# A change to a kernel

A Trainium2 kernel in raw Bass. Each change is traced through the code before it is run; then its result is given, and at the end why.

## The inputs

From the reference program:

~~~python
D_MODEL = 1024
BATCH = 1
SEQ = 128
DEPTH = 2
DEC_BATCH = 1
DEC_SEQ = 512
PAST_LEN = 128
GRID_W = 64
ROPE_BASE = 10000.0
EPS = 1e-6
Q_BLOCK = 128
H_M = 4
DK_M = 64
DV_M = 128
MLSTM_CHUNK = 64
F_BIAS = 3.0
H_A = 8
Q_RANK = 384
KV_RANK = 256
NOPE_A = 64
ROPE_A = 32
V_A = 64
H_D = 4
DK_D = 64
DV_D = 128
D_FF = 4 * D_MODEL
IN_SPLITS = (H_M * DK_M, H_M * DK_M, H_M * DV_M, H_M * DV_M, 4 * H_M,
             Q_RANK, KV_RANK, ROPE_A,
             H_D * 2 * DK_D, H_D * 2 * DK_D, H_D * DV_D,
             3 * D_MODEL)
IN_COLS = (2 * H_M * DK_M + 2 * H_M * DV_M + 4 * H_M + Q_RANK + KV_RANK + ROPE_A
           + 4 * H_D * DK_D + H_D * DV_D + 3 * D_MODEL)
kernel_name = "hybrid_mlstm_mla_diffattn_dit_step"
~~~

The reference program's inputs, by name, type and shape:

~~~text
x_prompt: float32 [1, 128, 1024]
x_sample: float32 [1, 512, 1024]
c: float32 [1, 1024]
cache_mla_ckv: float32 [1, 2, 128, 256]
cache_mla_krope: float32 [1, 2, 128, 32]
cache_diff_k: float32 [1, 2, 128, 4, 128]
cache_diff_v: float32 [1, 2, 128, 4, 128]
state_mlstm_C: float32 [1, 2, 2, 4, 64, 128]
state_mlstm_n: float32 [1, 2, 2, 4, 64]
state_mlstm_m: float32 [1, 2, 2, 4]
c_ctx: float32 [1024]
w_mod: float32 [2, 1024, 6144]
b_mod: float32 [2, 6144]
norm1_g: float32 [2, 1024]
w_in: float32 [2, 1024, 6832]
mlstm_gate_b: float32 [2, 16]
mlstm_norm_g: float32 [2, 512]
mla_q_norm_g: float32 [2, 384]
mla_w_q_up: float32 [2, 384, 768]
mla_kv_norm_g: float32 [2, 256]
mla_w_kv_up: float32 [2, 256, 1024]
diff_lambda: float32 [2, 4, 64]
diff_norm_g: float32 [2, 512]
w_br_mlstm: float32 [2, 512, 1024]
w_br_mla: float32 [2, 512, 1024]
w_br_diff: float32 [2, 512, 1024]
w_out: float32 [2, 1024, 1024]
norm2_g: float32 [2, 1024]
w_ff1: float32 [2, 1024, 4096]
w_ff2: float32 [2, 4096, 1024]
final_norm_g: float32 [1024]
~~~

## The kernel

This version passes the check below. Parts that the changes do not touch are left out, as marked.

~~~python
import math
from contextlib import ExitStack
import numpy as np
import concourse.bass as bass
from concourse import mybir
D = 1024
CTX, LAT, PAST = 128, 512, 128
DEPTH = 2
T = CTX + LAT
TK = T + PAST
HALF = T // 2
P = 128
KD = D // P
H_M, DK_M, DV_M = 4, 64, 128
H_A, NOPE, ROPE, V_A = 8, 64, 32, 64
Q_RANK, KV_RANK = 384, 256
KQ, KKV = Q_RANK // P, KV_RANK // P
# ... lines 18 to 25 left out
BLK = 1024
# ... lines 27 to 36 left out
RAW, SPLIT = 4, 2
# ... lines 38 to 53 left out
ORDER = ring_order()
PLACE = {block: place for place, block in enumerate(ORDER)}
assert len(PLACE) == DEPTH * (DENSE + MOD_BLOCKS) - MOD_A
USE_ORDER = [("norm1", 1), ("mv", 2), ("mg", 1), ("mq", 2), ("mk", 2), ("mo", 1), ("bc", 3), ("mo", 1), ("bc", 3),
# ... lines 58 to 64 stand in the diff
    USES += _n
USE["dk"] = USE["dq"][4:]
# ... lines 67 to 77 stand in the diff
    FIRST_SQ[_name] = SQUARES
    SQUARES += _n
FIRST_SQ_USED, SQ_USED = {}, 0
for _name, _n in SQ_STAGES:
    FIRST_SQ_USED[FIRST_SQ[_name]] = SQ_USED
    SQ_USED += _n - 1 if _name != "dn" else 0
NORMS = {"norm1": 0, "kn": 1, "qn": 2, "dn": 3, "norm2": 7}
N_NORMS = 8
SOURCES = {"dn": 0, "norm2": 4, "norm1": 12}
N_SOURCES = 20
def _columns(parts):
    at, out = 0, {}
# ... lines 90 to 96 left out
CONST, CONST_W = _columns([("ones", P), ("ident", P), ("eps", 1), ("cos_d", LAT), ("sin_d", LAT), ("cos_a", LAT), ("sin_a", LAT), ("mask_f", P),
                           ("mask_b", P), ("row_sel", UNITS * P)])
EARLY = CONST["eps"][1]
# ... lines 100 to 106 left out
LATE = 4
# ... lines 108 to 120 left out
def trunk(nc, xT, condT, consts, small_d, past_d, first_d, w_d, yT, o_ckv, o_kr, o_dk, o_dv, o_C, o_m):
# ... lines 122 to 124 left out
    with ctx:
        base = [(nc.sbuf_base + 63) // 64 * 64]
        def at(name, shape, offset, dt=f32):
            return nc.alloc_sbuf_tensor_at(name, shape, dt, offset=offset)
# ... lines 129 to 132 left out
        def sem(name):
            return ctx.enter_context(nc.semaphore(name))
        x = sb("x", [P, KD, T])
        act_hi, act_lo = sb("act_hi", [P, KD, T], f32r), sb("act_lo", [P, KD, T], f32r)
        raw = sb("raw", [P, RAW, BLK])
# ... lines 138 to 141 left out
        cst = sb("cst", [P, CONST_W])
        small = sb("small", [P, SMALL_W])
        cond = sb("cond", [P, KD, 32])
        mods = sb("mods", [P, DEPTH, 48, 2])
        scale1, scale2 = sb("scale1", [P, KD, 2]), sb("scale2", [P, KD, 2])
        cols = sb("cols", [P, 32])
        mod_row = sb("mod_row", [P, 2, 256])
        rs = sb("rs", [P, T])
        sq = sb("sq", [P, 2, T])
        t1, t2 = sb("t1", [P, T]), sq[:, 1, :]
        stage = sb("stage", [P, 2, T])
        A0 = base[0]
# ... lines 154 to 168 left out
        rms = at("rms", [P, H_M, 5], A0 + 73728)
        q_a, o_a = at("q_a", [96, H_A, T], A0), at("o_a", [P, 4, T], A0)
        k_a = at("k_a", [96, H_A, TK], A0 + 20480)
        qn_hi, qn_lo = at("qn_hi", [P, KQ, T], A0 + 20480, f32r), at("qn_lo", [P, KQ, T], A0 + 28160, f32r)
        acq = at("acq", [P, KQ, T], A0 + 35840)
        oa_hi, oa_lo = at("oa_hi", [P, 4, T], A0 + 50176, f32r), at("oa_lo", [P, 4, T], A0 + 60416, f32r)
        v_a, ckv = at("v_a", [P, 6, 512], A0 + 45056), at("ckv", [P, KKV, TK], A0 + 45056)
        ckv_hi, ckv_lo = at("ckv_hi", [P, KKV, TK], A0 + 57344, f32r), at("ckv_lo", [P, KKV, TK], A0 + 63488, f32r)
        prob_a = at("prob_a", [P, 2, T], A0 + 57344)
        probT_a = at("probT_a", [P, 4, 5, P], A0 + 62464)
        q_d, k_d = at("q_d", [P, 4, T], A0), at("k_d", [P, 4, TK], A0 + 10240)
        v_d = at("v_d", [P, 6, 512], A0 + 22528)
# ... lines 181 to 187 stand in the diff
        one = [last_two[:, b, :] for b in range(2)]
        def c_(name, rows_=slice(0, P)):
            return cst[rows_, CONST[name][0]:CONST[name][1]]
        def s_(name, rows_=slice(0, P)):
# ... lines 192 to 197 left out
            return (two, last_two)[n % 2][:, :, 0:3 * (DV_M + 1)].rearrange("p b (s e) -> p b s e", e=DV_M + 1)
        def num_slot(n, i):
            return slots(n)[:, i // 3, i % 3, :]
        def tokens(i):
# ... lines 202 to 207 stand in the diff
        split_ready, block_used = sem("split_ready"), sem("block_used")
        ready, free = [sem("ready_a"), sem("ready_b")], [sem("free_a"), sem("free_b")]
        cond_loaded = sem("cond_loaded")
        x_loaded, cst_loaded, small_loaded = sem("x_loaded"), sem("cst_loaded"), sem("small_loaded")
# ... lines 212 to 221 left out
        rs_ready, rs_used = sem("rs_ready"), sem("rs_used")
        whole, hi_done, lo_done = sem("whole"), sem("hi_done"), sem("lo_done")
        src_ready = sem("src_ready")
# ... lines 225 to 233 left out
        gate_ready, y_done = sem("gate_ready"), sem("y_done")
        past_loaded = sem("past_loaded")
        raw_kept, roped = sem("raw_kept"), sem("roped")
        kv_norm_done, k_rope_done, kn_copied = sem("kv_norm_done"), sem("k_rope_done"), sem("kn_copied")
# ... lines 238 to 244 stand in the diff
        lam_sums, lam_exps = sem("lam_sums"), sem("lam_exps")
        def buf(i):
            return big[i % 2], i % 2, i // 2
        def wait_free(pe, l, i, more=0):
            pe.wait_ge(free[i % 2], l * (USES // 2) + more + i // 2 + 1)
        def wait_ready(e, l, i, more=0):
            e.wait_ge(ready[i % 2], l * (USES // 2) + more + i // 2 + 1)
        def halves(t, n=HALF):
            return t[:, :, 0:n]
        def two_parts(ap, n=HALF):
            return ap.rearrange("p (a t) -> p a t", t=n)
        PARTS = [(0, 0, 0, CTX), (1, 0, CTX, HALF), (1, 1, 0, HALF)]
        GROUPS = [(0, 0, CTX), (1, CTX, T)]
        def prob_tile(prob, maps, i, m):
            return prob[:, maps * (i % 3) + m, :] if i % 3 < 2 else (t1, rs)[m]
# ... lines 260 to 264 left out
            return (0, CTX) if t == LATE else (CTX + P * t, CTX + P * t + P)
        block = ctx.enter_context(nc.Block())
        @block.sync
# ... lines 268 to 274 stand in the diff
                        sp.wait_ge(mod_block_used, of * MOD_BLOCKS + index + 1)
                    else:
                        sp.wait_ge(split_ready, of * DENSE + index + 1)
                sp.dma_start(raw[:, place % RAW, :], w_d[place]).then_inc(raw_loaded[place % RAW], 16)
            for k in range(KD):
                sp.wait_ge(y_final, k + 1)
                sp.dma_start(yT[:, k, :], x[:, k, :]).then_inc(stored, 16)
            sp.wait_ge(stored, 16 * KD)
        @block.gpsimd
        def _(pool):
# ... lines 285 to 293 left out
            def weighted_queries(l, g):
                pool.wait_ge(inter_ready, l * 4 + g + 1)
                nc.gpsimd.tensor_tensor(stage[:, g % 2, 0:LAT], stage[:, g % 2, 0:LAT], qm[:, g // 2, CTX:T],
                                        ALU.mult).then_inc(qw_ready, 1)
            def before_split(l, block):
                if block == FIRST_BLOCK["mo"] + 3:
                    pool.wait_ge(cst_loaded, 16)
# ... lines 301 to 307 left out
            for l in range(DEPTH):
                for block in range(DENSE):
                    before_split(l, block)
                    place, to = PLACE["dense", l, block], block % SPLIT
                    slot = place % RAW
                    pool.wait_ge(raw_loaded[slot], 16 * (place // RAW + 1))
                    if l * DENSE + block >= SPLIT:
                        pool.wait_ge(block_used, l * DENSE + block)
                    nc.gpsimd.tensor_tensor(w_hi[:, to, :], raw[:, slot, :],
                                            ones[:, 0:1].to_broadcast([P, BLK]), ALU.mult)
                    pool.drain()
                    nc.gpsimd.tensor_tensor(w_lo[:, to, :], raw[:, slot, :], w_hi[:, to, :].bitcast(f32),
                                            ALU.subtract).then_inc(split_ready, 1)
        @block.tensor
        def _(pe):
# ... lines 323 to 329 stand in the diff
                    slot, col = (first_block + b) % SPLIT, P * q
                    if q == 0:
                        block_start(l, first_block + b)
                    t, _, _ = buf(uses[m])
                    if k == 0:
                        wait_free(pe, l, uses[m])
# ... lines 336 to 344 stand in the diff
                        mm(ps, wh, al, start=False, stop=False)
                        last = mm(ps, wl, ah, start=False, stop=k == nk - 1)
                    if k == nk - 1:
                        last.then_inc(ready[uses[m] % 2], 1)
            def project_tokens(l, uses, first_block, arrived=None):
                wait_free(pe, l, uses[0])
                wait_free(pe, l, uses[1])
                outs = [big[0][:, 0, :], big[0][:, 1, :], big[1][:, 0, :], big[1][:, 1, :], two[:, 0, :]]
                for b in range(4):
                    block_start(l, first_block + b)
                    slot = (first_block + b) % SPLIT
                    if arrived is not None:
                        pe.wait_ge(lo_done, arrived(2 * b + 1))
                    for t in range(5):
                        for kk in range(2):
                            k = 2 * b + kk
                            wh, wl = w_hi[:, slot, 512 * kk:512 * kk + 512], w_lo[:, slot, 512 * kk:512 * kk + 512]
                            ah, al = act_hi[:, k, P * t:P * t + P], act_lo[:, k, P * t:P * t + P]
# ... lines 363 to 369 left out
            def sums(l, use, first_sq, n, gathered=None, off=0):
                wait_free(pe, l, use, off)
                t, b, _ = buf(use)
                for k in range(n) if gathered is None else (0, n - 1):
                    src = sq[:, k % 2, :]
                    if gathered is not None and k == 0:
                        src = t1
                        pe.wait_ge(gather_done, l * 2 + gathered)
                    else:
                        pe.wait_ge(sq_ready, l * SQUARES + first_sq + k + 1)
                    for h in range(2):
                        last = mm(t[:, h, 0:HALF], ones, src[:, h * HALF:(h + 1) * HALF], start=k == 0, stop=k == n - 1)
                    if k == n - 1:
                        last.then_inc(ready[b], 1)
                    elif gathered is None:
                        last.then_inc(sq_used, 1)
            def head_sums(l, name, heads):
                for h in heads:
                    n = h
                    pe.wait_ge(sq_ready, l * SQUARES + FIRST_SQ[name] + h + 1)
# ... lines 390 to 402 left out
            def mod_block(l, n, out):
# ... lines 404 to 407 left out
                else:
                    place = PLACE["mod", l, n]
                    pe.wait_ge(raw_loaded[place % RAW], 16 * (place // RAW + 1))
# ... lines 411 to 445 left out
            def merge(l, name, o_hi, o_lo, split_name, gate_hook=None, pair_hook=None):
                for p in range(4):
# ... lines 448 to 454 left out
                    project(l, USE[name][4 * p + 2:], place_in(FIRST_BLOCK, name, 3 * p + 2),
                            2, 4, o_hi, o_lo,
                            arrived=(lambda k: l * SPLITS + FIRST_SPLIT[split_name] + k + 1) if p == 0 else None)
                    if pair_hook:
                        pair_hook(p)
            def attend(l, name, maps, side, unit0, set0, q_of, k_of, v_of, heads, prob, probT, beside=None):
                units = attention_units(heads, side)
                def scores(i):
# ... lines 463 to 467 left out
                    for m in range(maps):
                        use = USE[name][maps * i + m]
                        wait_free(pe, l, use)
                        ps, b, _ = buf(use)
# ... lines 472 to 517 left out
            for l in range(DEPTH):
# ... lines 519 to 652 left out
                project(l, USE["qup"], FIRST_BLOCK["qup"], 8, KQ, qn_hi, qn_lo,
                        arrived=lambda k: l * SPLITS + FIRST_SPLIT["q"] + k + 1)
                project(l, USE["kr"], FIRST_BLOCK["kr"], 1, KD, act_hi, act_lo)
                project(l, USE["kvn"], FIRST_BLOCK["kvn"], 4, KKV, ckv_hi, ckv_lo, n=TK // 2,
                        arrived=lambda k: l * SPLITS + FIRST_SPLIT["kv"] + k + 1)
                block_start(l, FIRST_BLOCK["kvv"])
                slot = FIRST_BLOCK["kvv"] % SPLIT
                for i in range(3):
                    use = USE["kvv"][i]
                    wait_free(pe, l, use)
                    ps, b, _ = buf(use)
                    for tt in range(2):
                        t = 2 * i + tt
                        for kk in range(KKV):
                            wh, wl = w_hi[:, slot, 512 * kk:512 * kk + 512], w_lo[:, slot, 512 * kk:512 * kk + 512]
                            ah, al = ckv_hi[:, kk, P * t:P * t + P], ckv_lo[:, kk, P * t:P * t + P]
# ... lines 669 to 693 left out
                    if p == 0:
                        pe.wait_ge(o_copied, l * 16 + 16)
                    head_sums(l, "dn", (p,))
                merge(l, "merge_a", oa_hi, oa_lo, "oa", None, behind_pair_a)
# ... lines 698 to 710 stand in the diff
                                    if m == 8 else None)
            sums(DEPTH, 0, 0, KD, 1)
        @block.scalar
        def _(act):
            f = nc.scalar.activation
            def squares(l, first_sq, tiles, sources_wait=True, only=None):
                for k, ap in enumerate(tiles):
                    if only is not None and k not in only:
                        continue
                    if sources_wait is not None:
                        act.wait_ge(src_ready, sources_wait(k))
                    if k >= 2:
                        act.wait_ge(sq_used, l * SQ_USED + FIRST_SQ_USED[first_sq] + k - 1)
                    f(sq[:, k % 2, :], ap, ACT.Square).then_inc(sq_ready, 1)
            def inverse_root(l, use, norm, n):
                t, b, _ = buf(use)
                act.wait_ge(rs_used, l * N_NORMS + norm + 1)
                wait_ready(act, l, use)
                f(two_parts(rs[:, :]), halves(t), ACT.Ln, bias=eps, scale=1.0 / n).then_inc(free[b], 1)
                act.drain()
                f(rs[:, :], rs[:, :], ACT.Exp, scale=-0.5).then_inc(rs_ready, 1)
            def small_root(l, t, norm, n):
                act.wait_ge(rs_used, l * N_NORMS + norm + 1)
                act.wait_ge(small_sum, l * 2 + norm - NORMS["kn"] + 1)
                f(two_parts(rs[:, :]), halves(t), ACT.Ln, bias=eps, scale=1.0 / n)
                act.drain()
                f(rs[:, :], rs[:, :], ACT.Exp, scale=-0.5).then_inc(rs_ready, 1)
            def head_square(l, name, tiles, h):
                act.wait_ge(src_ready, l * N_SOURCES + SOURCES[name] + h + 1)
                f(sq[:, h % 2, :], tiles[:, h, :], ACT.Square).then_inc(sq_ready, 1)
            def head_root(l, name, h):
                act.wait_ge(rs_used, l * N_NORMS + NORMS[name] + h + 1)
                act.wait_ge(head_sum, l * 4 + h + 1)
                f(two_parts(rs[:, :]), halves((two, last_two)[h % 2]), ACT.Ln, bias=eps, scale=1.0 / P)\
                    .then_inc(head_sum_free, 1)
# ... lines 746 to 756 stand in the diff
                wait_ready(act, l, use)
                act.wait_ge(y_done, l * 24 + first_gate + m + 1)
                t, b, _ = buf(use)
                f(two_parts(stage[:, m % 2, :]), halves(t), ACT.Tanh, scale=0.5).then_inc(free[b], 1)
# ... lines 761 to 766 left out
            def attend(l, name, maps, side, unit0, set0, heads, prob, probT, exp0, beside=None):
                units = attention_units(heads, side)
                def exps(i):
# ... lines 770 to 772 left out
                    for m in range(maps):
                        use = USE[name][maps * i + m]
                        ps, b, _ = buf(use)
# ... lines 776 to 782 left out
                        f(out, src, ACT.Exp, bias=neg_max[:, col:col + 1],
                          accum_out=row_sum[:, col:col + 1]).then_inc(free[b], 1)
                        act.drain().then_inc(exped, 1)
                def copyT(i):
# ... lines 787 to 791 left out
                    f(probT[:, i % (2 * side), :, :].rearrange("p c q -> p (c q)")[:, 0:n],
                      two[:, :, :].rearrange("p a c -> p (a c)")[:, 0:n], ACT.Copy).then_inc(pT_copied, 1)
# ... lines 794 to 808 left out
            def keep_row(l, c, src):
# ... lines 810 to 813 left out
                f(mod_row[:, q % 2, :], src, ACT.Copy).then_inc(row_copied, 1)
            def rows_beside(l):
                def hook(i):
                    if i % 10 == 8:
                        keep_row(l, 2 + i // 10, one[1][:, 256:512])
# ... lines 819 to 825 stand in the diff
                    last.then_inc(hi_done, 1)
            x_tiles = [x[:, k, :] for k in range(KD)]
            act.dma_start(cond[:, :, :], condT).then_inc(cond_loaded, 16)
# ... lines 829 to 835 stand in the diff
            act.wait_ge(early_loaded, 16)
            act.wait_ge(x_loaded, 16)
            act.wait_ge(silu_done, 1)
            for l in range(DEPTH):
                if l == 0:
# ... lines 841 to 846 stand in the diff
                shifted_hi(l, "h1", 0)
                if l == 0:
                    lambda_exps(0)
                wait_ready(act, l, USE["mv"][0])
                wait_ready(act, l, USE["mv"][1])
                for b in range(2):
                    f(vm[:, 2 * b:2 * b + 2, :, 0:DV_M], big[b][:, :, :].rearrange("p a (h e) -> p a h e", e=DV_M),
                      ACT.Copy).then_inc(free[b], 1)
                f(vm[:, 4, :, 0:DV_M], two[:, 0, :].rearrange("p (h e) -> p h e", e=DV_M), ACT.Copy).then_inc(vm_ready, 1)
# ... lines 856 to 860 left out
                f(rows[5][:, :], rows[5][:, :], ACT.Ln, bias=ones[0:ROWS, 0:1]).then_inc(soft_rows, 1)
                for m in range(2):
                    wait_ready(act, l, USE["mq"][m])
                    t, b, _ = buf(USE["mq"][m])
                    f(two_parts(qm[:, m, :]), halves(t), ACT.Copy, scale=DK_M ** -0.5).then_inc(free[b], 1)
                for m in range(2):
                    wait_ready(act, l, USE["mk"][m])
                    t, b, _ = buf(USE["mk"][m])
                    f(two_parts(km[:, m, :]), halves(t), ACT.Copy).then_inc(free[b], 1)
                act.drain().then_inc(qk_ready, 1)
                def output_gate(m):
                    wait_ready(act, l, USE["mo"][m])
                    t, b, _ = buf(USE["mo"][m])
                    f(two_parts(mo_th[:, m, :]), halves(t), ACT.Tanh, scale=0.5).then_inc(free[b], 1)
# ... lines 875 to 877 left out
                def weights_of_state(g):
# ... lines 879 to 882 left out
                    for n in (2 * g, 2 * g + 1):
                        _, d, h, _, par = unit(n)
                        r = slice(par, par + 64)
                        last = f(stage[r, g % 2, 0:LAT], bc_all[r, H_M * d + h, CTX:T], ACT.Exp,
                                 bias=s_("m0", r)[:, H_M * d + h:H_M * d + h + 1])
                    last.then_inc(inter_ready, 1)
                def exps(g):
                    d = g % 2
                    for j in key_tiles(d):
                        for n in (2 * g, 2 * g + 1):
# ... lines 893 to 896 left out
                            bias = acol[:, 0 if j == LATE else j + 1, row:row + 1]
# ... lines 898 to 912 left out
                def head_squares(g):
                    for n in (2 * g, 2 * g + 1):
                        h = unit(n)[2]
                        act.wait_ge(num_added, l * H_M + h + 1)
                        f(bc_all[:, H_M + h, :], bc_all[:, h, :], ACT.Square).then_inc(h_squared, 1)
                act.wait_ge(rows_ready, l + 1)
                f(rows[5][:, :], rows[1][:, :], ACT.Exp, scale=-1.0).then_inc(expm_ready, 1)
# ... lines 920 to 946 left out
                t, b, _ = buf(USE["acq"][0])
                f(two_parts(acq[:, 0, :]), halves(t), ACT.Copy).then_inc(free[b], 1)
# ... lines 949 to 952 left out
                f(rms[:, :, :], ssq[:, :, :], ACT.Ln, bias=eps, scale=1.0 / DV_M)
                act.drain()
                f(rms[:, :, :], rms[:, :, :], ACT.Exp, scale=-0.5).then_inc(rms_ready, 1)
                for k in range(1, KQ):
                    wait_ready(act, l, USE["acq"][k])
# ... lines 958 to 964 stand in the diff
                        act.wait_ge(state_stored, l * 48 + 48)
                        act.dma_start(ckv[:, :, T:TK], past_d[l, :, PAST_C["ckv"][0]:PAST_C["ckv"][1]]
                                      .rearrange("p (k t) -> p k t", t=PAST)).then_inc(past_loaded, 16)
                        for k in range(KKV):
                            wait_ready(act, l, USE["ckv"][k])
                            t, b, _ = buf(USE["ckv"][k])
                            f(two_parts(ckv[:, k, 0:T]), halves(t), ACT.Copy).then_inc(free[b], 1)
                        act.drain()
                    if m == 3:
                        squares(l, FIRST_SQ["kn"], [ckv[:, k, 0:T] for k in range(KKV)], None)
                        small_root(l, two, NORMS["kn"], KV_RANK)
                        act.wait_ge(past_loaded, l * 64 + 16)
                        round_tiles(l, "kv", [(ckv_hi[:, k, :], ckv[:, k, :]) for k in range(KKV)])
# ... lines 978 to 983 left out
                scale = (NOPE + ROPE) ** -0.5
                for m in range(8):
# ... lines 986 to 988 left out
                    if m < 4:
                        f(two_parts(q_a[0:64, 2 * m, :]), halves(t)[0:64], ACT.Copy, scale=scale)
                        f(two_parts(q_a[0:64, 2 * m + 1, :]), halves(t)[64:128], ACT.Copy, scale=scale)\
                            .then_inc(free[b], 1)
                    else:
                        if m >= 6:
                            act.wait_ge(roped, l * 11 + 1)
                        f(two_parts(stage[:, m % 2, :]), halves(t), ACT.Copy, scale=scale).then_inc(free[b], 1)
# ... lines 997 to 1004 left out
                f(two_parts(stage[64:128, 0, :]), halves(t)[64:128], ACT.Copy).then_inc(free[b], 1)
                act.drain().then_inc(raw_kept, 1)
                act.dma_start(o_kr[l], stage[64:96, 0, 0:CTX]).then_inc(kr_stored, 16)
                for m in range(4):
# ... lines 1009 to 1012 left out
                    f(two_parts(k_a[0:64, 2 * m + 1, :], TK // 2), halves(t, TK // 2)[64:128], ACT.Copy)\
                        .then_inc(free[b], 1)
# ... lines 1015 to 1021 left out
                round_tiles(l, "oa", [(oa_hi[:, k, :], o_a[:, k, :]) for k in range(4)])
                act.wait_ge(lo_done, l * SPLITS + FIRST_SPLIT["oa"] + 4)
# ... lines 1024 to 1026 left out
                for m in range(8):
# ... lines 1028 to 1031 left out
                    f(two_parts(stage[:, m % 2, :]), halves(t), ACT.Copy, scale=DK_D ** -0.5 if m < 4 else 1.0)\
                        .then_inc(free[b], 1)
# ... lines 1034 to 1040 left out
                f(v_d[:, 0:2, :], big[0][:, :, :], ACT.Copy).then_inc(free[0], 1)
                f(v_d[:, 2:4, :], big[1][:, :, :], ACT.Copy).then_inc(free[1], 1)
                f(v_d[:, 4, :], two[:, 0, :], ACT.Copy)
# ... lines 1044 to 1047 left out
                def behind_gate_a(m):
                    if m % 2:
                        h = m // 2
                        head_square(l, "dn", q_d, h)
                        head_root(l, "dn", h)
                        head_hi(l, "od", q_d, od_hi, h)
# ... lines 1054 to 1078 stand in the diff
                squares(l + 1, FIRST_SQ["norm1"], x_tiles, lambda k: l * N_SOURCES + SOURCES["norm1"] + k + 1)
            inverse_root(DEPTH, 0, 0, D)
        @block.vector
        def _(dve):
            v = nc.vector
            def remainder(l, name, k, lo, src, hi, more=0):
                dve.wait_ge(hi_done, l * SPLITS + more + (FIRST_SPLIT[name] + k + 1))
                v.tensor_tensor(lo, src, hi.bitcast(f32), ALU.subtract).then_inc(lo_done, 1)
            def gather(l, first_sq, k):
                if 0 < k < KD - 1:
                    dve.wait_ge(sq_ready, l * SQUARES + first_sq + k + 1)
                    v.tensor_tensor(t1[:, :], sq[:, 0, :] if k == 1 else t1[:, :], sq[:, k % 2, :], ALU.add)\
                        .then_inc(sq_used, 2 if k == 1 else 1)
                    dve.drain()
                    if k == KD - 2:
                        dve.drain().then_inc(gather_done, 1)
            def merge(l, name, first_gate, behind=None):
                for m in range(8):
# ... lines 1097 to 1101 left out
                    v.scalar_tensor_tensor(two_parts(dst), two_parts(stage[:, m % 2, :]), 1.0, halves(t), ALU.add,
                                           ALU.mult).then_inc(free[b], 1)
                    dve.drain()
                    if first_gate == 0:
                        dve.drain().then_inc(y_done, 1)
                    else:
                        v.tensor_tensor(y[:, m, :], y[:, m, :], t1[:, :], ALU.add).then_inc(y_done, 1)
                        dve.drain()
                    if first_gate == 16:
                        dve.drain().then_inc(whole, 1)
                    if behind:
                        behind(m)
            def attend(l, name, maps, side, unit0, set0, heads, prob, exp0, out, lay_out=None, beside=None):
                units = attention_units(heads, side)
                def maxes(i):
                    h, t = units[i]
                    for m in range(maps):
                        use = USE[name][maps * i + m]
                        wait_ready(dve, l, use)
                        ps, b, _ = buf(use)
# ... lines 1122 to 1125 left out
                def normalise(i):
# ... lines 1127 to 1133 left out
                    if maps == 1:
                        v.tensor_scalar(p0, p0, row_sum[:, c0:c0 + 1], None, ALU.mult).then_inc(p_ready, 1)
# ... lines 1136 to 1149 left out
                for i in range(-1, n + 3):
# ... lines 1151 to 1155 left out
                    if 0 <= i < n:
                        normalise(i)
                    if i >= side + 2 and i % side == 0:
                        outputs((i - side - 2) // side)
# ... lines 1160 to 1166 stand in the diff
            dve.wait_ge(cond_done, 1)
            silu = t1[:, 0:32 * KD].rearrange("p (k g) -> p k g", g=32)
            v.scalar_tensor_tensor(silu, silu, 1.0, cond[:, :, :], ALU.add, ALU.mult)
            dve.drain()
            v.tensor_scalar(cond[:, :, :], silu, 0.5, None, ALU.mult).then_inc(silu_done, 1)
            v.memset(cols[:, 0:32], 0.0)
            dve.drain()
            def start_lambda(l):
                dve.wait_ge(small_loaded, l * 16 + 16)
                lam = s_("lam").rearrange("p (a d) -> p a d", d=DK_D)
                v.tensor_tensor(t1[:, 0:64], lam[:, 0, :], lam[:, 1, :], ALU.mult)
# ... lines 1178 to 1210 left out
            def scale_x(scale, m):
                for g, a, b in GROUPS:
                    v.tensor_scalar(y[:, m, a:b], x[:, m, a:b], scale[:, m, g:g + 1], None, ALU.mult)
                dve.drain()
            def shift_and_split(l, norm, split_name, first_shift, scaled=True):
                dve.wait_ge(rs_ready, l * N_NORMS + NORMS[norm] + 1)
                for k in range(KD + 1):
                    if k < KD:
                        if scaled:
                            v.tensor_tensor(y[:, k, :], y[:, k, :], rs[:, :], ALU.mult).then_inc(whole, 1)
                        else:
                            for g, a, b in GROUPS:
                                last = v.scalar_tensor_tensor(y[:, k, a:b], x[:, k, a:b], scale1[:, k, g:g + 1],
                                                              rs[:, a:b], ALU.mult, ALU.mult)
                            last.then_inc(whole, 1)
                    if k:
                        dve.wait_ge(hi_done, l * SPLITS + FIRST_SPLIT[split_name] + k)
                        for g, a, b in GROUPS:
                            last = v.scalar_tensor_tensor(act_lo[:, k - 1, a:b], y[:, k - 1, a:b],
                                                          mods[:, l, first_shift + k - 1, g:g + 1],
                                                          act_hi[:, k - 1, a:b].bitcast(f32), ALU.add, ALU.subtract)
                        last.then_inc(lo_done, 1)
                    dve.drain()
                v.memset(cols[:, 31:32], 0.0).then_inc(rs_used, 1)
            for l in range(DEPTH):
# ... lines 1236 to 1252 left out
                v.tensor_scalar(two_parts(rows[1][:, :]), halves(t)[64:64 + ROWS], s_("gb")[64:64 + ROWS, 1:2], None,
                                ALU.add).then_inc(free[b], 1)
# ... lines 1255 to 1374 left out
                def norm_behind(m):
# ... lines 1376 to 1384 left out
                    if m == 5:
                        dve.wait_ge(rs_ready, l * N_NORMS + NORMS["qn"] + 1)
                        for k in range(KQ):
                            v.scalar_tensor_tensor(acq[:, k, :], acq[:, k, :], s_("ng_q")[:, k:k + 1], rs[:, :], ALU.mult,
                                                   ALU.mult).then_inc(whole, 1)
                        dve.drain().then_inc(rs_used, 1)
# ... lines 1391 to 1416 left out
                for i in range(3):
# ... lines 1418 to 1420 left out
                    v.tensor_copy(v_a[:, 2 * i:2 * i + 2, :], t[:, :, :]).then_inc(free[b], 1)
                dve.drain().then_inc(v_copied, 1)
                attend(l, "ma", 1, 2, 0, 0, H_A, prob_a, 0, o_a, None, mods_beside(l))
                for k in range(4):
                    dve.drain().then_inc(whole, 1)
# ... lines 1426 to 1457 left out
                for h in range(H_D):
                    dve.drain().then_inc(src_ready, 1)
                    dve.drain()
                def norm_head(m):
                    if m % 2:
                        h = m // 2
                        dve.wait_ge(rs_ready, l * N_NORMS + NORMS["dn"] + h + 1)
                        v.scalar_tensor_tensor(q_d[:, h, :], q_d[:, h, :], g_diff[:, h:h + 1], rs[:, :], ALU.mult,
                                               ALU.mult).then_inc(whole, 1)
                        dve.drain().then_inc(rs_used, 1)
# ... lines 1468 to 1470 left out
                def split_y(m):
                    for k in range(0, 6) if m == 5 else ([m] if m > 5 else []):
                        dve.wait_ge(hi_done, l * SPLITS + FIRST_SPLIT["y"] + k + 1)
                        v.scalar_tensor_tensor(act_lo[:, k, :], y[:, k, :], 0.5, act_hi[:, k, :].bitcast(f32),
                                               ALU.mult, ALU.subtract).then_inc(lo_done, 1)
                    dve.drain()
                merge(l, "merge_d", 16, split_y)
                def add_to_x(l, use, m, gate):
                    wait_ready(dve, l, use)
                    t, b, _ = buf(use)
                    for n, (g, h, a, z) in enumerate(PARTS):
                        o = h * HALF
                        last = v.scalar_tensor_tensor(x[:, m, o + a:o + z], t[:, h, a:z],
# ... lines 1484 to 1505 stand in the diff
                            dve.drain()
                    if l + 1 < DEPTH and c == FF_CHUNKS - 2:
                        start_lambda(l + 1)
                    for m in range(8):
                        add_to_x(l, USE["ff"][16 * c + 8 + m], m, 5)
                        if last_c:
                            dve.drain().then_inc(src_ready, 1)
                            if l + 1 < DEPTH:
                                scale_x(scale1, m)
                            gather(l + 1, FIRST_SQ["norm1"], m - 1)
# ... lines 1516 to 1518 left out
            dve.wait_ge(rs_ready, DEPTH * N_NORMS + 1)
# ... lines 1520 to 1529 left out
    m, _, k, _ = tiles.shape
# ... lines 1531 to 1535 left out
def _blocks(i, l):
# ... lines 1537 to 1549 left out
    kn, kv = ku[:, :, :NOPE].reshape(KV_RANK, -1), ku[:, :, NOPE:].reshape(KV_RANK, -1)
# ... lines 1551 to 1589 left out
        _, d, h, pair, par = unit(n)
# ... lines 1591 to 1662 left out
~~~

## The check

Each version is built for the chip and then run in the instruction-level simulator with its race detector on. The run must end, and the outputs must be finite and agree with the reference within bounds. A version can fail by a data race, a semaphore race, a deadlock, NaN or inf, wrong values, a read of memory that it has not written, or a refusal by the build. The simulator fills memory that was never written with NaN and refuses most reads of bytes that still belong to an earlier tile.

## Change 1, to the kernel above

~~~diff
--- before.py
+++ after.py
@@ -58,7 +58,7 @@
              ("ms", 1), ("mo", 1), ("ms", 1), ("mo", 1), ("ms", 18), ("acq", KQ), ("mt", H_M), ("merge_m", 2),
              ("ckv", KKV), ("merge_m", 14), ("qup", 8), ("kr", 1), ("kvn", 4), ("kvv", 3), ("ma", H_A * 5),
              ("dq", 8), ("dv", 2), ("da", H_D * 10), ("merge_a", 16), ("merge_d", 16),
-             ("wout", 8), ("norm2", 1), ("ff", 64)]
+             ("wout", 8), ("ff", 1), ("norm2", 1), ("ff", 63)]
 USE, USES = {}, 0
 for _name, _n in USE_ORDER:
     USE.setdefault(_name, []).extend(range(USES, USES + _n))
@@ -67,11 +67,12 @@
 assert USES % 2 == 0
 def place_in(table, name, i):
     return table[name] + i if i < 2 or name + " rest" not in table else table[name + " rest"] + i - 2
-SPLIT_STAGES = [("h1", 8), ("om", 4), ("kv", KKV), ("q", KQ), ("oa", 4), ("od", 4), ("y", 8), ("h2", 8), ("ff", 32)]
+SPLIT_STAGES = [("h1", 8), ("om", 4), ("kv", KKV), ("q", KQ), ("oa", 4), ("od", 4), ("y", 8), ("u", 8), ("ff", 32)]
 FIRST_SPLIT, SPLITS = {}, 0
 for _name, _n in SPLIT_STAGES:
     FIRST_SPLIT[_name] = SPLITS
     SPLITS += _n
+WHOLES = FIRST_SPLIT["u"]
 SQ_STAGES = [("norm1", 8), ("kn", KKV), ("qn", KQ), ("dn", 4), ("norm2", 8)]
 FIRST_SQ, SQUARES = {}, 0
 for _name, _n in SQ_STAGES:
@@ -181,7 +182,8 @@
         prob_d = at("prob_d", [P, 4, T], A0 + 34816)
         probT_d = at("probT_d", [P, 2, 5, P], A0 + 45056)
         od_hi, od_lo = at("od_hi", [P, 4, T], A0 + 10240, f32r), at("od_lo", [P, 4, T], A0 + 20480, f32r)
-        ff_hi, ff_lo = at("ff_hi", [P, 8, T], A0, f32r), at("ff_lo", [P, 8, T], A0 + 20480, f32r)
+        u_hi, u_lo = at("u_hi", [P, KD, T + 2], A0, f32r), at("u_lo", [P, KD, T + 2], A0 + 20544, f32r)
+        ff_hi, ff_lo = act_hi, act_lo
         big = [ctx.enter_context(nc.psum_tensor(f"big{b}", [P, 2, 512], f32)) for b in range(2)]
         two = ctx.enter_context(nc.psum_tensor("two", [P, 2, 512], f32))
         last_two = ctx.enter_context(nc.psum_tensor("last_two", [P, 2, 512], f32))
@@ -202,6 +204,8 @@
             return slice(0, CTX) if i == LATE else slice(CTX + P * i, CTX + P * i + P)
         g_half, g_diff, neg_lam = cols[:, 0:4], cols[:, 4:8], cols[:, 8:9]
         lam_tmp = cols[:, 9:12]
+        shift_hi, shift_lo = sem("shift_hi"), sem("shift_lo")
+        shift_out = cols[:, 28:32].rearrange("p (s g) -> p s g", g=2)
         neg_max, row_sum = cols[:, 12:16], cols[:, 16:20]
         raw_loaded = [sem(f"raw_loaded{i}") for i in range(RAW)]
         mod_block_used = sem("mod_block_used")
@@ -238,7 +242,7 @@
         qnope_copied, v_copied = sem("qnope_copied"), sem("v_copied")
         maxed, exped, p_ready = sem("maxed"), sem("exped"), sem("p_ready")
         pT_ready, pT_copied, o_ready, o_copied = sem("pT_ready"), sem("pT_copied"), sem("o_ready"), sem("o_copied")
-        relu_ready, relu_used = sem("relu_ready"), sem("relu_used")
+        scaled, squared = sem("scaled"), sem("squared")
         x_updated, y_final = sem("x_updated"), sem("y_final")
         stored, state_stored, ckv_stored = sem("stored"), sem("state_stored"), sem("ckv_stored")
         kr_stored, diff_stored = sem("kr_stored"), sem("diff_stored")
@@ -268,7 +272,10 @@
         def _(sp):
             for n in range(MOD_A):
                 sp.dma_start(first_mod[:, n, :], first_d[n]).then_inc(first_mod_loaded[n // 4], 16)
-            for place, block in enumerate(ORDER):
+                if n == KD - 1:
+                    for place in range(SPLIT):
+                        sp.dma_start(raw[:, place, :], w_d[place]).then_inc(raw_loaded[place], 16)
+            for place in range(SPLIT, len(ORDER)):
                 if place >= RAW:
                     kind, of, index = ORDER[place - RAW]
                     if kind == "mod":
@@ -323,7 +330,7 @@
             mm = nc.tensor.matmul
             def block_start(l, b):
                 pe.wait_ge(split_ready, l * DENSE + b + 1)
-            def project(l, uses, first_block, tiles, nk, hi, lo, n=HALF, arrived=None):
+            def project(l, uses, first_block, tiles, nk, hi, lo, n=HALF, arrived=None, more=0):
                 for p in range(tiles * nk):
                     m, k = divmod(p, nk)
                     b, q = divmod(p, 8)
@@ -336,9 +343,10 @@
                     if arrived is not None and m == 0:
                         pe.wait_ge(lo_done, arrived(k))
                     for h in range(2):
-                        ps = t[:, h, 0:n]
+                        z = n + more * h
+                        ps = t[:, h, 0:z]
                         wh, wl = w_hi[:, slot, col:col + P], w_lo[:, slot, col:col + P]
-                        ah, al = hi[:, k, h * n:h * n + n], lo[:, k, h * n:h * n + n]
+                        ah, al = hi[:, k, h * n:h * n + z], lo[:, k, h * n:h * n + z]
                         first = mm(ps, wh, ah, start=k == 0, stop=False)
                         if q == 0 and h == 0:
                             first.then_inc(block_used, 1)
@@ -698,13 +706,15 @@
                 merge(l, "merge_d", od_hi, od_lo, "od")
                 project(l, USE["wout"], FIRST_BLOCK["wout"], 8, KD, act_hi, act_lo,
                         arrived=lambda k: l * SPLITS + FIRST_SPLIT["y"] + k + 1)
-                sums(l, USE["norm2"][0], FIRST_SQ["norm2"], KD, 2)
                 for c in range(FF_CHUNKS):
                     block = FIRST_BLOCK["ff"] + 16 * c
                     for m in range(16):
+                        if c == 0 and m == 1:
+                            sums(l, USE["norm2"][0], FIRST_SQ["norm2"], KD, 2)
                         if m < 8:
-                            project(l, USE["ff"][16 * c + m:], block + m, 1, KD, act_hi, act_lo,
-                                    arrived=(lambda k: l * SPLITS + FIRST_SPLIT["h2"] + k + 1) if m == 0 else None)
+                            project(l, USE["ff"][16 * c + m:], block + m, 1, KD, u_hi, u_lo,
+                                    arrived=(lambda k: l * SPLITS + FIRST_SPLIT["u"] + k + 1)
+                                    if c == 0 and m == 0 else None, more=2)
                         else:
                             project(l, USE["ff"][16 * c + m:], block + m, 1, KD, ff_hi, ff_lo,
                                     arrived=(lambda k: l * SPLITS + c * 8 + FIRST_SPLIT["ff"] + k + 1)
@@ -746,11 +756,11 @@
                 act.drain()
                 f(rs[:, :], rs[:, :], ACT.Exp, scale=-0.5).then_inc(rs_ready, 1)
             def head_hi(l, split_name, tiles, hi, h):
-                act.wait_ge(whole, l * SPLITS + FIRST_SPLIT[split_name] + h + 1)
+                act.wait_ge(whole, l * WHOLES + FIRST_SPLIT[split_name] + h + 1)
                 f(hi[:, h, :], tiles[:, h, :], ACT.Copy).then_inc(hi_done, 1)
             def round_tiles(l, name, pairs, scale=None):
                 for k, (hi, src) in enumerate(pairs):
-                    act.wait_ge(whole, l * SPLITS + FIRST_SPLIT[name] + k + 1)
+                    act.wait_ge(whole, l * WHOLES + FIRST_SPLIT[name] + k + 1)
                     f(hi, src, ACT.Copy, scale=1.0 if scale is None else scale).then_inc(hi_done, 1)
             def gate(l, name, first_gate, m):
                 use = USE[name][4 * (m // 2) + m % 2]
@@ -819,7 +829,7 @@
                 return hook
             def shifted_hi(l, split_name, first_shift):
                 for k in range(KD):
-                    act.wait_ge(whole, l * SPLITS + FIRST_SPLIT[split_name] + k + 1)
+                    act.wait_ge(whole, l * WHOLES + FIRST_SPLIT[split_name] + k + 1)
                     for g, a, b in GROUPS:
                         last = f(act_hi[:, k, a:b], y[:, k, a:b], ACT.Identity,
                                  bias=mods[:, l, first_shift + k, g:g + 1])
@@ -829,7 +839,6 @@
             act.dma_start(cst[:, 0:EARLY], consts[:, 0:EARLY]).then_inc(early_loaded, 16)
             act.dma_start(x[:, :, :], xT).then_inc(x_loaded, 16)
             load_small(0)
-            act.dma_start(cst[:, EARLY:], consts[:, EARLY:]).then_inc(cst_loaded, 16)
             act.wait_ge(started, 1)
             act.wait_ge(cond_loaded, 16)
             f(t1[:, 0:32 * KD].rearrange("p (k g) -> p k g", g=32), cond[:, :, :], ACT.Tanh, scale=0.5).then_inc(cond_done, 1)
@@ -841,6 +850,7 @@
                     squares(0, FIRST_SQ["norm1"], x_tiles, None)
                     inverse_root(0, USE["norm1"][0], NORMS["norm1"], D)
                     keep_row(0, 0, two[:, 0, 0:256])
+                    act.dma_start(cst[:, EARLY:], consts[:, EARLY:]).then_inc(cst_loaded, 16)
                     keep_row(0, 1, two[:, 1, 0:256])
                 else:
                     inverse_root(l, USE["norm1"][0], NORMS["norm1"], D)
@@ -958,7 +968,7 @@
                     t, b, _ = buf(USE["acq"][k])
                     f(two_parts(acq[:, k, :]), halves(t), ACT.Copy).then_inc(free[b], 1)
                 for h in range(H_M):
-                    act.wait_ge(whole, l * SPLITS + FIRST_SPLIT["om"] + h + 1)
+                    act.wait_ge(whole, l * WHOLES + FIRST_SPLIT["om"] + h + 1)
                     f(om_hi[:, h, :], mo_th[:, h, :], ACT.Copy).then_inc(hi_done, 1)
                 def behind_gate_m(m):
                     if m == 1:
@@ -1054,25 +1064,28 @@
                 merge(l, "merge_a", 8, 0, behind_gate_a)
                 merge(l, "merge_d", 16)
                 round_tiles(l, "y", [(act_hi[:, k, :], y[:, k, :]) for k in range(KD)], scale=0.5)
-                squares(l, FIRST_SQ["norm2"], [x[:, k, :] for k in range(KD)],
-                        lambda k: l * N_SOURCES + SOURCES["norm2"] + k + 1)
+                f(u_hi[:, :, T:T + 2], mods[:, l, 24:32, :], ACT.Copy).then_inc(shift_hi, 1)
+                for k in range(KD):
+                    act.wait_ge(src_ready, l * N_SOURCES + SOURCES["norm2"] + k + 1)
+                    for g, a, b in GROUPS:
+                        last = f(u_hi[:, k, a:b], x[:, k, a:b], ACT.Copy, scale=scale2[:, k, g:g + 1])
+                    last.then_inc(hi_done, 1)
+                    squares(l, FIRST_SQ["norm2"], x_tiles, None, [k])
                 inverse_root(l, USE["norm2"][0], NORMS["norm2"], D)
-                shifted_hi(l, "h2", 24)
-                def relu(c, m):
-                    use = USE["ff"][16 * c + m]
-                    wait_ready(act, l, use)
-                    act.wait_ge(relu_used, l * 32 + c * 8 + (m + 1))
-                    t, b, _ = buf(use)
-                    f(two_parts(sq[:, m % 2, :]), halves(t), ACT.Relu).then_inc(free[b], 1)
-                    act.drain().then_inc(relu_ready, 1)
+                def relu_square(c, m):
+                    act.wait_ge(scaled, l * 32 + c * 8 + m + 1)
+                    for g, a, b in GROUPS:
+                        f(sq[:, m % 2, a:b], sq[:, m % 2, a:b], ACT.Relu, bias=shift_out[:, m % 2, g:g + 1])
+                    act.drain()
+                    if c * 8 + m >= 2:
+                        act.wait_ge(lo_done, l * SPLITS + FIRST_SPLIT["ff"] + c * 8 + m - 1)
+                    f(stage[:, m % 2, :], sq[:, m % 2, :], ACT.Square).then_inc(squared, 1)
                 def round_ff(c, m):
-                    act.wait_ge(whole, l * SPLITS + c * 8 + (FIRST_SPLIT["ff"] + m + 1))
+                    act.drain()
                     f(ff_hi[:, m, :], stage[:, m % 2, :], ACT.Copy).then_inc(hi_done, 1)
                 for c in range(FF_CHUNKS):
-                    relu(c, 0)
                     for m in range(8):
-                        if m + 1 < 8:
-                            relu(c, m + 1)
+                        relu_square(c, m)
                         round_ff(c, m)
                     if c == FF_CHUNKS - 2 and l + 1 < DEPTH:
                         lambda_exps(l + 1)
@@ -1160,7 +1173,7 @@
                     if beside and i >= 0:
                         beside(i)
                 dve.drain()
-            for s, n in ((free[0], 1), (free[1], 1), (rs_used, 1), (y_done, 2), (relu_used, 2)):
+            for s, n in ((free[0], 1), (free[1], 1), (rs_used, 1), (y_done, 2)):
                 v.memset(cols[:, 0:1], 0.0).then_inc(s, n)
                 dve.drain()
             v.memset(cols[:, 0:1], 0.0).then_inc(started, 1)
@@ -1484,22 +1497,42 @@
                                                       mods[:, l, 8 * gate + m, g:g + 1], x[:, m, o + a:o + z],
                                                       ALU.mult, ALU.add)
                     return last.then_inc(free[b], 1)
+                def split_u(k):
+                    dve.wait_ge(hi_done, l * SPLITS + FIRST_SPLIT["u"] + k + 1)
+                    for g, a, b in GROUPS:
+                        last = v.scalar_tensor_tensor(u_lo[:, k, a:b], x[:, k, a:b], scale2[:, k, g:g + 1],
+                                                      u_hi[:, k, a:b].bitcast(f32), ALU.mult, ALU.subtract)
+                    last.then_inc(lo_done, 1)
+                    dve.drain()
                 for m in range(KD):
                     add_to_x(l, USE["wout"][m], m, 2)
                     dve.drain().then_inc(src_ready, 1)
-                    scale_x(scale2, m)
-                    gather(l, FIRST_SQ["norm2"], m - 1)
-                shift_and_split(l, "norm2", "h2", 24)
+                    if m == 0:
+                        dve.wait_ge(shift_hi, l + 1)
+                        v.tensor_tensor(u_lo[:, :, T:T + 2], mods[:, l, 24:32, :], u_hi[:, :, T:T + 2].bitcast(f32),
+                                        ALU.subtract)
+                    if m:
+                        split_u(m - 1)
+                        gather(l, FIRST_SQ["norm2"], m - 1)
+                split_u(KD - 1)
                 for c in range(FF_CHUNKS):
                     last_c = c == FF_CHUNKS - 1
                     if last_c and l + 1 < DEPTH:
                         finish_lambda(l + 1)
                     for m in range(9):
                         if m < 8:
-                            dve.wait_ge(relu_ready, l * 32 + c * 8 + (m + 1))
-                            v.tensor_tensor(stage[:, m % 2, :], sq[:, m % 2, :], sq[:, m % 2, :], ALU.mult)\
-                                .then_inc(whole, 1)
-                            dve.drain().then_inc(relu_used, 1)
+                            use = USE["ff"][16 * c + m]
+                            wait_ready(dve, l, use)
+                            t, b, _ = buf(use)
+                            if c == 0 and m == 0:
+                                dve.wait_ge(rs_ready, l * N_NORMS + NORMS["norm2"] + 1)
+                            if c * 8 + m >= 2:
+                                dve.wait_ge(squared, l * 32 + c * 8 + m - 1)
+                            v.tensor_tensor(two_parts(sq[:, m % 2, :]), halves(t), two_parts(rs[:, :]), ALU.mult)
+                            v.tensor_copy(shift_out[:, m % 2, :], t[:, 1, HALF:HALF + 2]).then_inc(free[b], 1)
+                            dve.drain().then_inc(scaled, 1)
+                            if c * 8 + m == 31:
+                                dve.drain().then_inc(rs_used, 1)
                         if m:
                             remainder(l, "ff", c * 8 + m - 1, ff_lo[:, m - 1, :], stage[:, (m - 1) % 2, :],
                                       ff_hi[:, m - 1, :])
~~~

### Trace

1. Hunks in order.
- USE_ORDER: `("ff", 1), ("norm2", 1), ("ff", 63)`.
- SPLIT_STAGES: "h2" becomes "u", and WHOLES is added.
- u_hi/u_lo sit at A0; ff_hi/ff_lo alias act_hi/act_lo.
- New semaphores shift_hi, shift_lo; shift_out is cols 28:32; scaled/squared replace relu_ready/relu_used.
- SP issues raw places 0 and 1 after first_mod block 7.
- `project` gains `more`, widening half 1.
- PE sums norm2 after ff tile 0; chunk inputs become u_hi/u_lo.
- ACT: `whole` waits use WHOLES; the cst load moves later; u_hi is written and squares interleave; relu_square replaces relu.
- DVE: relu_used priming goes; split_u, rs scaling and the shift copy are added.

2. Uses. With B the first wout use, wout takes B..B+7, ff0 is B+8, norm2 is B+9, ff1 is B+10. PE issues wout, ff tile 0, `sums` at `c == 0 and m == 1`, then ff tile 1, the same order. The total is unchanged, so `USES % 2 == 0` holds. Does ff0 holding one buffer block the sum? The sum is in the other, released by wout tile 7 in add_to_x. ff0 is released by DVE after rs_ready, which needs only the sum. ff1 shares ff0's buffer and waits on its free. No cycle.

3. Counts of `whole`. Increments per layer now: h1 8, om 4, kv 2, q 3, oa 4, od 4, y 8 = 33. FIRST_SPLIT["u"] is 33, so WHOLES matches; the two removed producers were h2 and ff. The kv producer is left out. hi_done and lo_done still make 33+8+32 = 73: split_u gives 8 lo_done, the ACT u loop 8 hi_done. shift_hi is one per layer against `l + 1`.

4. Space for u. One tensor is 8*642*4 = 20544 bytes; u_lo starts at 20544 and ends at 41088, below probT_d at 45056. Could PE still read od_hi/od_lo when ACT writes u_hi? ACT has passed round_tiles "y" k=7, whose `whole` follows the DVE read of the last merge_d result; every merge matmul precedes that ready. The attention buffers are older still. Waits for the output DMAs out of k_d and v_d are in left out lines.

5. First reads of u. ACT writes columns 640:642 of u_hi, then shift_hi; DVE waits on it at m == 0 and writes u_lo's columns. Nothing increments lo_done there. Is it covered? At m=1 `dve.drain().then_inc(src_ready, 1)` comes before split_u(0), whose lo_done PE awaits. u_hi[k] travels hi_done, DVE, lo_done. Half 1 reads 320:642 and writes t[:, 1, 0:322], 1288 bytes of a 2048 byte bank. All bytes read are written.

6. The wout loop on DVE and ACT. m=0: src_ready 1, ACT u_hi[0], square 0. m=1: DVE split_u(0) wants hi_done 1; gather(0) does nothing. m=2: split_u(1), gather(1) wants square 1, gives sq_used 2. ACT square 2 wants 1, square 3 wants 2, square 4 wants 3 from gather(2) at m=3. Square 7 wants 6 from gather(5) at m=6. Total 2+5 = 7 = SQ_USED share. gather(6) at m=7 raises gather_done; split_u(7) wants hi_done 8, which ACT raises before square 7. It closes without a cycle. x[:, m-1] is drained before split_u reads it.

7. sq, t1 and rs. The delayed PE sum reads t1 and sq[:, 1]. DVE's first overwrite of sq waits rs_ready of norm2, downstream of that sum; start_lambda's t1 write is later. rs is now read for all 32 tiles; rs_used comes after a drain at index 31, once per layer as before. The next inverse_root wants (l+1)*8+1: one primed plus eight per layer meets it exactly.

8. The feed-forward loop. j=0: DVE awaits ready and rs_ready, writes sq[:, 0] and shift_out slot 0, then scaled 1; ACT does Relu, drains, Square to stage 0, squared 1, hi. j=1: DVE does slot 1, then remainder 0. j=2: DVE wants squared 1, ACT wants lo_done +1 from remainder 0, issued in iteration 1. At chunk ends, m=8 gives remainder 7; next j=8 wants squared 7 and lo_done +7, both already due. Last j=31 wants squared 30. Slots match. The free increment is on the tensor_copy, after the tensor_tensor reading the same bank; DVE is strict FIFO by the Trainium skill's TensorE page, and add_to_x puts free on its last read likewise.

9. ff_hi aliasing act_hi. The first write follows scaled 1, after ff0 ready, so wout's reads are complete: the Trainium skill's TensorE page says matmuls complete in program order. Chunk c+1 writes follow its own tile 0, behind all second-half matmuls of chunk c. Layer 1's shifted_hi follows norm1, hence all of ff.

10. Values. PE forms W(x·scale2) and W·shift; rs multiplies only the first; Relu adds shift_out by group 0 for 0:128 and 1 for the rest, matching mods' last index. Algebra equals the old y·rs + shift. Half of y is untouched by this.

11. Operands. DVE tensor_tensor has one PSUM input and an SBUF rs. ScalarE takes per-partition scale and bias, and the scale2 reads follow src_ready from DVE. f32r outputs come from engine writes. Whether the builder objects to Copy with a pointer scale the skill does not say; the ScalarE page says ACTIVATE takes one. cols 31 is also memset in shift_and_split, but only after norm1's rs_ready. Other users of cols 28:32 are not printed.

12. Startup. raw slots 0 and 1 receive places 0 and 1 once, and the loop resumes at 2. The cst DMA writes columns past EARLY; keep_row(0, 0) must finish without them. Its waits are left out; a mod row needs cond and weights. relu_used has no remaining wait. Net two extra semaphores.

13. Forecast. No fault follows from the printed lines. The riskiest access is ff_hi over act_hi, closed by wait_ready before `scaled`; next is the undecorated u_lo shift write, closed by the src_ready drain. Residual risk lies in unseen users of cols 28:32, the moved cst load and the Copy scale. A pass is expected.

Verdict before the run: it passes the check (chance of passing: 80 in 100).

### Result

The version passed the check. It also gave the right result on a Trainium2 chip.

## Why change 1 passed

A near version deadlocked:

~~~text
DeadlockException: Deadlock detected!
simulate(): machine quiescent with 55 timeline(s) still parked — deadlock:
  core 0 I-11158: parked on SemWait { wait: SyncWait { sync_type: semaphore, id: 139, ant_name: Some("lo_done"), wait_mode: sem_ge_imm, wait_value: Some(75), wait_reg: None }, receive_overhead_ns: 29 }
  core 0 I-11175
~~~

From that version to this one:

~~~diff
--- before.py
+++ after.py
@@ -73,4 +73,5 @@
     FIRST_SPLIT[_name] = SPLITS
     SPLITS += _n
+WHOLES = FIRST_SPLIT["u"]
 SQ_STAGES = [("norm1", 8), ("kn", KKV), ("qn", KQ), ("dn", 4), ("norm2", 8)]
 FIRST_SQ, SQUARES = {}, 0
@@ -756,9 +757,9 @@
                 f(rs[:, :], rs[:, :], ACT.Exp, scale=-0.5).then_inc(rs_ready, 1)
             def head_hi(l, split_name, tiles, hi, h):
-                act.wait_ge(whole, l * SPLITS + FIRST_SPLIT[split_name] + h + 1)
+                act.wait_ge(whole, l * WHOLES + FIRST_SPLIT[split_name] + h + 1)
                 f(hi[:, h, :], tiles[:, h, :], ACT.Copy).then_inc(hi_done, 1)
             def round_tiles(l, name, pairs, scale=None):
                 for k, (hi, src) in enumerate(pairs):
-                    act.wait_ge(whole, l * SPLITS + FIRST_SPLIT[name] + k + 1)
+                    act.wait_ge(whole, l * WHOLES + FIRST_SPLIT[name] + k + 1)
                     f(hi, src, ACT.Copy, scale=1.0 if scale is None else scale).then_inc(hi_done, 1)
             def gate(l, name, first_gate, m):
@@ -829,5 +830,5 @@
             def shifted_hi(l, split_name, first_shift):
                 for k in range(KD):
-                    act.wait_ge(whole, l * SPLITS + FIRST_SPLIT[split_name] + k + 1)
+                    act.wait_ge(whole, l * WHOLES + FIRST_SPLIT[split_name] + k + 1)
                     for g, a, b in GROUPS:
                         last = f(act_hi[:, k, a:b], y[:, k, a:b], ACT.Identity,
@@ -968,5 +969,5 @@
                     f(two_parts(acq[:, k, :]), halves(t), ACT.Copy).then_inc(free[b], 1)
                 for h in range(H_M):
-                    act.wait_ge(whole, l * SPLITS + FIRST_SPLIT["om"] + h + 1)
+                    act.wait_ge(whole, l * WHOLES + FIRST_SPLIT["om"] + h + 1)
                     f(om_hi[:, h, :], mo_th[:, h, :], ACT.Copy).then_inc(hi_done, 1)
                 def behind_gate_m(m):
~~~

The easiest place to break was the count of `whole`. The old kernel raised it for every split stage, 73 per layer. This change removes the `whole` increments of "h2" (8, in `shift_and_split`) and of the feed-forward loop (32). What remains is 8+4+2+3+4+4+8 = 33, which is `FIRST_SPLIT["u"]`. `hi_done` and `lo_done` still rise by 73. So the ACT waits need `l * WHOLES`, while the other two keep `l * SPLITS`.

The near version differs only there. Layer 0 multiplies the stride by zero and runs. In layer 1 `shifted_hi(l, "h1", 0)` asks for `whole` 73+1 = 74, but layer 0 left 33, and even all eight of layer 1's "h1" increments would reach only 41. In fact DVE makes two of them, to 35, before its first `hi_done` wait. ACT raises no further `hi_done`, so DVE's `dve.wait_ge(hi_done, ...)` stops and `lo_done` stays at 73. The message shows a wait for `lo_done` at 75, which is likely PE's `arrived(2 * b + 1)` at b = 0 in layer 1: 73+2. The parked wait is downstream of the stall; the message does not print the `whole` wait.

The deciding rule comes from the code: a per-layer wait stride must equal the increments per layer.

The trace in hindsight. The forecast was right. Step 3 decided it: 33 for `whole`, 73 for `hi_done` and `lo_done`. Its kv producer is left out, and so is the om producer, which the step did not name; the pass supports the count. Step 11 is false in "Other users of cols 28:32 are not printed": `v.memset(cols[:, 0:32], 0.0)` is printed and covers them; on DVE it comes after `started` and `silu_done` and ahead of the layer loop, so it does no harm. Steps 4 and 12 rested partly on left-out lines (output DMA waits, `keep_row` waits). The pass and the chip's right result settle the open doubts of the pointer scale on Copy, the moved `cst` load and the shift columns for these inputs. The near version on a chip is not run.

To carry over. When a change removes some increments of a semaphore whose waits use a per-layer stride shared with other semaphores, recount each semaphore's increments per layer and check the first wait of the second layer against that sum.
